# A change to a kernel

A Trainium2 kernel in raw Bass. Each change is traced through the code before it is run; then its result is given, and at the end why.

## The inputs

From the reference program:

~~~python
D_MODEL = 1024
BATCH = 1
SEQ = 256
DEPTH = 2
HEAD_DIM = 64
N_HEADS = D_MODEL // HEAD_DIM
N_KV_GROUPS = 2
HEADS_PER_GROUP = N_HEADS // N_KV_GROUPS
KV_DIM = N_KV_GROUPS * HEAD_DIM
CMP_BLOCK = 32
CMP_STRIDE = 16
CMP_HIDDEN = 256
SEL_BLOCK = 64
N_SELECT = 16
WINDOW = 512
Q_BLOCK = 128
SEL_FORCE = 100.0
ROPE_THETA = 10000.0
SCALE = HEAD_DIM ** -0.5
LRU_WIDTH = D_MODEL
LRU_HEADS = 16
LRU_BLOCK = LRU_WIDTH // LRU_HEADS
LRU_C = 8.0
CONV_WIDTH = 4
SSM_INNER = D_MODEL
SSM_HEAD_DIM = 64
SSM_HEADS = SSM_INNER // SSM_HEAD_DIM
SSM_GROUPS = 2
SSM_STATE = 128
SSM_CHUNK = 128
SSM_CONV_DIM = SSM_INNER + 2 * SSM_GROUPS * SSM_STATE
PEER_HEADS = 8
PEER_KEYS = 128
PEER_EXPERTS = PEER_KEYS * PEER_KEYS
PEER_QUERY_DIM = 256
PEER_HALF = PEER_QUERY_DIM // 2
PEER_TOPK = 16
PEER_CHUNK = 128
N_BRANCH = 3
IN_COLS = sum(IN_SIZES)
EPS = 1e-6
NEG = -1e30
kernel_name = 'hybrid_nsa_rglru_ssd_peer'
~~~

The reference program's inputs, by name, type and shape:

~~~text
x: float32 [1, 256, 1024]
positions: int32 [1, 256]
mix_norm_g: float32 [2, 1024]
w_in: float32 [2, 1024, 9536]
q_norm_g: float32 [2, 64]
k_norm_g: float32 [2, 64]
cmp_pe_k: float32 [2, 32, 64]
cmp_pe_v: float32 [2, 32, 64]
cmp_k_w1: float32 [2, 2048, 256]
cmp_k_w2: float32 [2, 256, 64]
cmp_v_w1: float32 [2, 2048, 256]
cmp_v_w2: float32 [2, 256, 64]
lru_conv_w: float32 [2, 4, 1024]
lru_conv_b: float32 [2, 1024]
lru_w_r: float32 [2, 16, 64, 64]
lru_b_r: float32 [2, 1024]
lru_w_i: float32 [2, 16, 64, 64]
lru_b_i: float32 [2, 1024]
lru_lambda: float32 [2, 1024]
ssm_conv_w: float32 [2, 4, 1536]
ssm_conv_b: float32 [2, 1536]
ssm_dt_bias: float32 [2, 16]
ssm_a_log: float32 [2, 16]
ssm_d: float32 [2, 16]
ssm_norm_g: float32 [2, 1024]
w_branch: float32 [2, 3, 1024, 1024]
w_out: float32 [2, 1024, 1024]
ffn_norm_g: float32 [2, 1024]
peer_w_q: float32 [2, 1024, 2048]
peer_sub_keys: float32 [2, 8, 2, 128, 128]
peer_u: float32 [2, 16384, 1024]
peer_v: float32 [2, 16384, 1024]
~~~

## The kernel

This version passes the check below. Parts that the changes do not touch are left out, as marked.

~~~python
from contextlib import ExitStack
import numpy as np
import concourse.bass as bass
from concourse import mybir
ALU = mybir.AluOpType
ACT = mybir.ActivationFunctionType
F32 = mybir.dt.float32
I32 = mybir.dt.int32
U32 = mybir.dt.uint32
F32R = mybir.dt.float32r
AX = mybir.AxisListType.X
P = 128
D = 1024
S = 256
L = 2
NT = S // P
KT = D // P
DH = 64
G = 2
# ... lines 20 to 25 stand in the diff
HALF = DH // 2
FX = 12
CONV = 4
PAD = CONV - 1
SH = 16
PH = 8
TOPK = 16
NKEY = 128
KV0, KV1, Q0, LX0, W1K, W1V, XBC0, LG0, MG0, Z0 = 0, 1, 2, 4, 6, 7, 8, 11, 13, 19
BR0, OUT0, PQ0 = 21, 27, 29
GROUPS = 33
PIECES = 2 * GROUPS
WCOL = 2048
RING = 4
HIS = 3
FIRST = 2
UNSPLIT = range(2 * W1K, 2 * XBC0)
# ... lines 43 to 56 left out
C_ID, C_UP, C_STRICT, C_CAUSAL, C_CMPB, C_CMPM, C_INV, C_IOTA, C_HEAD, CONSTS = (
# ... lines 58 to 66 left out
XR = 4
# ... lines 68 to 97 left out
def constants():
# ... lines 99 to 104 left out
    for t in range(NT):
        end = 16 * np.arange(NCMP)[None, :] + 31
        ok = end <= k + t * P
        c[:, C_CMPB + 16 * t:C_CMPB + 16 * t + NCMP] = np.where(ok, 0, NEG)
        c[:, C_CMPM + 16 * t:C_CMPM + 16 * t + NCMP] = ok
# ... lines 110 to 126 left out
def times(ap, n):
    return ap.unsqueeze(1).to_broadcast([ap.shape[0], n, ap.shape[1]])
def trunk(nc, x_in, pos_tok, pos_row, const, wstream, small, rows, mix_row, ffn_row, subkeys, xstream, out):
    V, A, PE, PO = nc.vector, nc.scalar, nc.tensor, nc.gpsimd
    with ExitStack() as ctx:
# ... lines 132 to 135 left out
        bank = [ctx.enter_context(nc.psum_tensor(f"bank{i}", [P, 512], F32)) for i in range(8)]
        cst = sb("cst", [P, CONSTS])
        ident = cst[:, C_ID:C_ID + P]
# ... lines 139 to 153 left out
        loaded = [sem(f"weights_loaded_{i}") for i in range(RING)]
# ... lines 155 to 159 left out
        s_proj, s_evac = sem("unit_multiplied"), sem("unit_taken")
# ... lines 161 to 174 left out
        s_ch, s_chg, s_cht, s_chtev = (sem("cmp_hidden"), sem("cmp_gelu"), sem("cmp_hidden_turned"),
                                       sem("cmp_hiddenT_taken"))
        s_blk = sem("cmp_blocks")
# ... lines 178 to 211 left out
        def layer_programs(layer):
# ... lines 213 to 216 left out
            def past(s):
                return layer * PER_LAYER[s.name]
            wide = ExitStack()
            ring = sb("ring", [P, RING, WCOL], F32, wide)
# ... lines 221 to 226 left out
            def load(sp, u):
                if u >= RING + FIRST:
                    sp.wait_ge(s_proj, past(s_proj) + u - RING + 1)
                elif layer:
                    sp.wait_ge(s_xu, past(s_xu))
                sp.dma_start(ring[:, u % RING], wstream[layer * PIECES + u]).then_inc(loaded[u % RING], 16)
# ... lines 233 to 238 left out
            def arrived(eng, u):
                if u < FIRST:
                    eng.wait_ge(s_first[u], past(s_first[u]) + 16)
                else:
                    eng.wait_ge(loaded[u % RING], past(loaded[u % RING]) + 16 * (u // RING + (u % RING >= FIRST)))
            def split_hi(act, u):
# ... lines 245 to 247 left out
                if nth(u) >= HIS + FIRST:
                    act.wait_ge(s_proj, past(s_proj) + piece(nth(u) - HIS) + 1)
                w, hi, _ = parts(u)
                A.activation(hi, w, ACT.Copy).then_inc(s_hi, 1)
            def split_lo(dve, u):
                if u >= PIECES:
                    return
                dve.wait_ge(s_hi, past(s_hi) + nth(u) + 1)
                w, hi, lo = parts(u)
                V.tensor_tensor(lo, w, hi.bitcast(F32), ALU.subtract).then_inc(s_lo, 1)
# ... lines 258 to 265 left out
            def token_half(pe, u, t, src, o, cols=256, merging=False):
                w = is_split(pe, u)
                for k in range(KT):
                    if merging and k % 2 == 0:
                        pe.wait_ge(s_op, past(s_op) + k // 2 + 1)
                    mm = three_passes(o, [a[:, k, t * P:(t + 1) * P] for a in src], [a[:, k, 0:cols] for a in w],
                                      k == 0, k == KT - 1)
                return mm
            def token_unit(pe, u, src, o, cols=256):
                for t in range(NT):
                    mm = token_half(pe, u, t, src, o[:, t * cols:(t + 1) * cols], cols)
                mm.then_inc(s_proj, 1)
            def feature_half(pe, u, f, src, o):
                w = is_split(pe, u)
                for k in range(KT):
                    mm = three_passes(o, [a[:, k, f * P:(f + 1) * P] for a in w], [a[:, k, :] for a in src],
                                      k == 0, k == KT - 1)
                return mm
            def feature_unit(pe, u, src, o):
                for f in range(2):
                    mm = feature_half(pe, u, f, src, o[:, f * S:(f + 1) * S])
                mm.then_inc(s_proj, 1)
            feat = (featH, featL)
            mix = ExitStack()
            with mix:
# ... lines 291 to 299 left out
                row = sb("row", [P, ROWS], F32, mix)
# ... lines 301 to 337 left out
                with mid:
                    kT = sb("kT", [P, 2, S], F32, mid)
                    vcmp = sb("vcmp", [8 * NCMP, 4, G, DH], F32, mid)
                    kcmpT = sb("kcmpT", [P, NCMP], F32, mid)
# ... lines 342 to 345 left out
                    kst = sb("kst", [NCMP, 4], F32, mid)
                    xc_flat = xcT[:].rearrange("p f s -> p (f s)")
                    flat = xbcT[:].rearrange("p f s -> p (f s)")
                    lx_free = lxT[:].rearrange("p f s -> p (f s)")
                    q_flat = qT[:].rearrange("p f s -> p (f s)")
                    kv_flat = tok_kv[:].rearrange("p t c -> p (t c)")
# ... lines 352 to 359 stand in the diff
                    shifted = big[:, 5120:6144].rearrange("p (j b q w) -> p j b q w", j=2, b=2, q=8)
                    a_sq = xb_flat[:, 2048:3072].rearrange("p (f s) -> p f s", f=HALF_LRU)
                    yaT = tok_q[:].rearrange("p t d -> p (t d)").rearrange("p (f s) -> p f s", f=KT)
                    sc = tok_z[:].rearrange("p t d -> p (t d)").rearrange("p (b j k) -> p b j k", b=2, j=4)
                    pTk = (lx_free[:, 0:1024].rearrange("p (b c) -> p b c", b=2),
                           flat[:, 0:1024].rearrange("p (b c) -> p b c", b=2))
                    pc = lx_free[:, 1024:1024 + 16 * NCMP].rearrange("p (h c) -> p h c", h=16)
                    pcT = lx_free[0:8 * NCMP, 1280:1792].rearrange("p (t c) -> p t c", t=NT)
# ... lines 368 to 372 left out
                    au = xb_flat[:, 0:1024].rearrange("p (b h l) -> p b h l", b=2, h=4)
                    dec = xb_flat[:, 1024:2048].rearrange("p (b h l) -> p b h l", b=2, h=4)
# ... lines 375 to 382 left out
                    LX, XBC, LG, MG, Z = 2 * LX0, 2 * XBC0, 2 * LG0, 2 * MG0, 2 * Z0
# ... lines 384 to 390 left out
                    def place(u):
                        if u < UNSPLIT.start:
                            return u
                        if u < XBC + 5:
                            return u - 4
                        if u == XBC + 5:
# ... lines 397 to 402 left out
                    SUMS, XS, BTOK, TAKEN = 38, 39, 43, 48
# ... lines 404 to 428 left out
                    def mixer_tensor(pe):
                        def turned(t):
                            for h in range(2):
                                pe.wait_ge(s_nrm, past(s_nrm) + 2 * t + h + 1)
                                for j in range(4):
                                    tr = PE.transpose(bank[4 + 2 * t + h][:, j * P:(j + 1) * P],
                                                      normed[:, t, (4 * h + j) * P:(4 * h + j + 1) * P], ident)
                                tr.then_inc(s_nt, 1)
# ... lines 437 to 444 left out
                        for u in range(FIRST):
                            token_half(pe, u, 1, feat, bank[u][:, 256:512]).then_inc(s_proj, 1)
# ... lines 447 to 455 left out
                        def kv_turned(t):
                            pe.wait_ge(s_krope, past(s_krope) + t + 1)
                            for j, c in enumerate((0, 128, 256, VC)):
                                tr = PE.transpose(bank[4 + t][:, j * P:(j + 1) * P], tok_kv[:, t, c:c + P], ident)
                            tr.then_inc(s_kvt, 1)
                        def q_turned(n):
# ... lines 462 to 467 left out
                            for j in range(4):
                                c = (4 * h + j) * P
                                tr = PE.transpose(bank[4 + h][:, j * P:(j + 1) * P], tok_q[:, t, c:c + P], ident)
                            tr.then_inc(s_qt, 1)
                        for u in range(FIRST, LX + 3):
                            unit(u)
# ... lines 474 to 494 stand in the diff
                        unit(XBC + 1)
                        pe.wait_ge(s_chtev, past(s_chtev) + 1)
                        for g in range(G):
                            for k in range(2):
                                PE.matmul(bank[6][0:NCMP, g * DH:(g + 1) * DH], chT[:, k, g * 16:g * 16 + NCMP], w2[:, 0, k, :],
                                          start=(k == 0), stop=(k == 1))
                        for g in range(G):
                            for k in range(2):
                                mm = PE.matmul(bank[6][0:8 * NCMP, (2 + g) * DH:(3 + g) * DH],
                                               chV[:, k, g].rearrange("p r c -> p (r c)"), w2[:, 1, k, :],
                                               start=(k == 0), stop=(k == 1))
                        mm.then_inc(s_co, 1)
                        unit(XBC + 2)
                        pe.wait_ge(s_ckn, past(s_ckn) + 1)
                        PE.transpose(bank[7][:, 0:NCMP], ck[:], ident[0:NCMP, 0:NCMP]).then_inc(s_ckt, 1)
                        unit(XBC + 3)
                        pe.wait_ge(s_qtev, past(s_qtev) + 4)
                        pe.wait_ge(s_cktev, past(s_cktev) + 1)
                        def cmp_scores(t):
# ... lines 514 to 517 left out
                            for i in range(NP):
                                for g in range(G):
                                    mm = PE.matmul(bank[2 + g][:, i * 16:i * 16 + NCMP], qT[g * DH:(g + 1) * DH, i, t * P:(t + 1) * P],
                                                   kcmpT[g * DH:(g + 1) * DH, :], start=True, stop=True)
                            mm.then_inc(s_cs, 1)
                        def scores(n):
# ... lines 524 to 529 left out
                            for b in range(2):
                                for g in range(G):
                                    mm = PE.matmul(bank[2 + g][:, b * nk:(b + 1) * nk],
                                                   qT[g * DH:(g + 1) * DH, i, t * P:(t + 1) * P],
                                                   kT[g * DH:(g + 1) * DH, b, 0:nk], start=True, stop=True)
                            mm.then_inc(s_sc, 1)
                        def turn(n):
# ... lines 537 to 544 left out
                            for k in range(t + 1):
                                for j in range(4):
                                    tr = PE.transpose(bank[4 + k][:, j * P:(j + 1) * P], sc[:, n % 2, j, k * P:(k + 1) * P], ident)
                            if i == 0:
# ... lines 549 to 551 left out
                                for h in range(2):
                                    tr = PE.transpose(bank[7][0:8 * NCMP, h * P:(h + 1) * P],
                                                      pc[:, 8 * h:8 * h + 8, :].rearrange("p h c -> p (h c)"), ident)
                            tr.then_inc(s_pt, 1)
                        def attend(n):
# ... lines 557 to 565 left out
                            for b, c in enumerate((VS, VW)):
                                for k in range(t + 1):
                                    for g in range(G):
                                        PE.matmul(o[g], tok_kv[:, k, c + g * DH:c + (g + 1) * DH],
                                                  pTk[k][:, n % 2, (2 * g + b) * P:(2 * g + b + 1) * P],
                                                  start=b == 0 and k == 0, stop=False)
                            for g in range(G):
                                mm = PE.matmul(o[g], vcmp[:, i % 4, g, :], pcT[:, t, i // 4 * P:(i // 4 + 1) * P],
                                               start=False, stop=True)
                            mm.then_inc(s_y, 1)
                        def lru_gates(pair):
                            pe.wait_ge(s_conv, past(s_conv) + pair // 2 + 1)
                            for f in (2 * pair, 2 * pair + 1):
# ... lines 579 to 582 left out
                                for j in range(2):
                                    mm = PE.matmul(lru_bank(f)[:, j * S:(j + 1) * S], w_lru[:, j, f, :], xcT[:, f, :],
                                                   start=True, stop=True)
                                mm.then_inc(s_lg, 1)
                        def xs_turned(n):
# ... lines 588 to 590 left out
                            for j in range(4):
                                tr = PE.transpose(bank_of(XS + n)[:, j * P:(j + 1) * P], xbcC[:, 4 * h + j, c * P:(c + 1) * P], ident)
                            tr.then_inc(s_xt, 1)
# ... lines 594 to 600 left out
                        for n in range(1, len(units) + 1):
# ... lines 602 to 608 left out
                            elif n == SUMS_AT:
                                room(SUMS)
                                for c in range(NT):
                                    PE.matmul(bank_of(SUMS)[:, 2 * c * SH:(2 * c + 1) * SH], upper, adt[:, c, :], start=True, stop=True)
                                    mm = PE.matmul(bank_of(SUMS)[:, (2 * c + 1) * SH:(2 * c + 2) * SH], strict, adt[:, c, :],
                                                   start=True, stop=True)
                                mm.then_inc(s_sd, 1)
                                for j in range(2):
                                    xs_turned(j)
                            else:
# ... lines 619 to 621 left out
                                for g in range(G):
                                    tr = PE.transpose(bank_of(BTOK)[:, g * P:(g + 1) * P], xbcC[:, 8 + g, 0:P], ident)
                                tr.then_inc(s_xt, 1)
# ... lines 625 to 637 left out
                        for c in range(NT):
                            for g in range(G):
                                mm = PE.matmul(bank[7][:, (2 * c + g) * P:(2 * c + g + 1) * P],
                                               xbcC[:, 8 + g, c * P:(c + 1) * P], xbcC[:, 10 + g, c * P:(c + 1) * P],
                                               start=True, stop=True)
                        mm.then_inc(s_cb, 1)
# ... lines 644 to 655 left out
                        def ssd_y(n):
# ... lines 657 to 663 left out
                            for j in range(4):
                                h = 4 * q + j
                                mm = PE.matmul(bank[4 + g][:, (h % 8) * DH:(h % 8 + 1) * DH], dec[:, n % 2, j, :],
                                               xdt[:, c, h * DH:(h + 1) * DH], start=True, stop=True)
                            mm.then_inc(s_yd, 1)
                        def gated_turned(n):
# ... lines 670 to 673 left out
                            for j in range(4):
                                tr = PE.transpose(bank[2 + h][:, j * P:(j + 1) * P],
                                                  tok_z[:, t, (4 * h + j) * P:(4 * h + j + 1) * P], ident)
                            tr.then_inc(s_zt, 1)
# ... lines 678 to 690 left out
                        for g in range(G):
                            PE.matmul(bank[g][:], xbcC[:, 10 + g, P:S], s0[:, g, :], start=True, stop=True).then_inc(s_yo, 1)
# ... lines 693 to 706 left out
                    def mixer_scalar(act):
# ... lines 708 to 710 left out
                        for t in range(NT):
# ... lines 712 to 719 left out
                            for h in range(2):
                                act.wait_ge(s_nt, past(s_nt) + 2 * t + h + 1)
                                A.activation(featH[:, 4 * h:4 * h + 4, t * P:(t + 1) * P],
                                             bank[4 + 2 * t + h][:].rearrange("p (f s) -> p f s", f=4), ACT.Copy).then_inc(s_fh, 1)
# ... lines 724 to 727 left out
                        def take(u, dst, cols=256):
                            act.wait_ge(s_proj, past(s_proj) + u + 1)
                            A.activation(dst, bank_of(place(u))[:, 0:2 * cols].rearrange("p (f s) -> p f s", f=2),
                                         ACT.Copy).then_inc(s_evac, 1)
                        def next_hi(u):
                            split_hi(act, piece(nth(u) + HIS))
                        def filler(u):
                            if u < LG:
                                dst = xbcT[:, 2 * (u - XBC):2 * (u - XBC) + 2, PAD:]
# ... lines 737 to 771 left out
                        for t in range(NT):
                            act.wait_ge(s_kvt, past(s_kvt) + t + 1)
                            for j, c in enumerate((0, 3)):
                                for g in range(G):
                                    src = bank[4 + t][g * DH:(g + 1) * DH, c * P:(c + 1) * P]
                                    A.activation(cT[0:DH, j, g, t * P:(t + 1) * P], src, ACT.Copy)
                                    if t == 0:
                                        A.activation(cT[DH:P, j, g, 0:P - 1], src[:, 1:P], ACT.Copy)
                                    else:
                                        A.activation(cT[DH:P, j, g, P - 1:S - 1], src, ACT.Copy)
                            A.activation(kT[:, :, t * P:(t + 1) * P],
                                         bank[4 + t][:, P:3 * P].rearrange("p (b s) -> p b s", b=2),
                                         ACT.Copy).then_inc(s_kvtev, 1)
                        take(LX + 3, lxT[:, 6:8, PAD:])
                        A.activation(gsig[:], tok_kv[:, :, GATE:GATE + 48], ACT.Sigmoid).then_inc(s_sig, 1)
# ... lines 787 to 800 stand in the diff
                        A.activation(kst[:, 0:2], kst[:, 0:2], ACT.Sqrt, scale=1 / DH).then_inc(s_ckrt, 1)
                        filler(XBC + 2)
                        act.wait_ge(s_ckt, past(s_ckt) + 1)
                        A.activation(kcmpT[:], bank[7][:, 0:NCMP], ACT.Copy).then_inc(s_cktev, 1)
                        filler(XBC + 3)
                        def exps(n):
# ... lines 807 to 813 left out
                        def take_turned(n):
# ... lines 815 to 817 left out
                            A.activation(pTk[0][:, n % 2, :], bank[4][:], ACT.Copy).then_inc(s_ptev_a, 1)
                            t, i = units[n]
                            if i == 0:
                                A.activation(pcT[:, t, :], bank[7][0:8 * NCMP, 0:2 * P], ACT.Copy).then_inc(s_pcev, 1)
# ... lines 822 to 833 left out
                        def lru_exp(half):
                            act.wait_ge(s_la, past(s_la) + half + 1)
# ... lines 836 to 838 left out
                        def lru_root(half):
                            act.wait_ge(s_lm, past(s_lm) + half + 1)
                            A.activation(gate_r[:], gate_r[:], ACT.Sqrt).then_inc(s_lsq, 1)
                        def take_xs(n):
                            c, h = n // 2, n % 2
                            act.wait_ge(s_xt, past(s_xt) + n + 1)
                            A.activation(xs_tok[:, c, h * 512:(h + 1) * 512], bank_of(XS + n)[:], ACT.Copy).then_inc(s_evac, 1)
                        cmp_exp(0)
                        filler(XBC + 4)
                        exps(0)
                        lru_sigmoid(0)
                        filler(XBC + 5)
                        exps(1)
                        lru_sigmoid(1)
                        for n in range(1, len(units) + 1):
# ... lines 854 to 867 left out
                            else:
# ... lines 869 to 871 left out
                                A.activation(b_tok[:], bank_of(BTOK)[:, 0:2 * P].rearrange("p (g n) -> p g n", g=G), ACT.Copy
                                             ).then_inc(s_evac, 1)
                            for half, at in enumerate(LRU_AT):
                                if n == at + 1:
                                    lru_exp(half)
                                elif n == at + 2:
                                    lru_root(half)
                            if n == NP + 1:
                                act.wait_ge(s_evac, past(s_evac) + place(LG + 3) + 1)
                                A.activation(lgT[:], lgT[:], ACT.Gelu_apprx_tanh).then_inc(s_lgg, 1)
# ... lines 882 to 899 left out
                        A.activation(yaH[:], yaT, ACT.Copy).then_inc(s_y0, 1)
                        take_z(0)
                        for g in range(G):
                            act.wait_ge(s_s0, past(s_s0) + g + 1)
                            A.activation(s0[:, g, :], bank[4 + g][:], ACT.Copy).then_inc(s_s0ev, 1)
# ... lines 905 to 913 left out
                        A.activation(lgH[:], lgT[:], ACT.Copy).then_inc(s_y0, 1)
# ... lines 915 to 989 left out
                    def mixer_vector(dve):
# ... lines 991 to 999 left out
                        def feat_lo(t):
                            for h in range(2):
                                at = (slice(None), slice(4 * h, 4 * h + 4), slice(t * P, (t + 1) * P))
                                dve.wait_ge(s_fh, past(s_fh) + 2 * t + h + 1)
                                V.tensor_tensor(featL[at], bank[4 + 2 * t + h][:].rearrange("p (f s) -> p f s", f=4),
                                                featH[at].bitcast(F32), ALU.subtract).then_inc(s_ntev, 1)
# ... lines 1006 to 1027 left out
                        def head_squares(src, nh, at, squares):
                            a = scr_a[:, 0:nh * DH].rearrange("p (h d) -> p h d", h=nh)
                            v = src.rearrange("p (h d) -> p h d", h=nh)
                            ss = st[:, at:at + nh]
# ... lines 1032 to 1036 left out
                        def head_norm_rope(src, nh, at, gain, root, done, t, between=None):
# ... lines 1038 to 1040 left out
                            ss = st[:, at:at + nh]
# ... lines 1042 to 1044 left out
                            dch.link(V.tensor_tensor(v, v, times(gain, nh), ALU.mult))
                            if between is not None:
                                split_lo(dve, between)
                            dch.add(V.tensor_tensor(a, v, times(rope_c[:, t, :], nh), ALU.mult))
                            dch.add(V.tensor_tensor(b[:, :, 0:HALF], v[:, :, HALF:DH],
                                                    times(rope_s[:, t, 0:HALF], nh), ALU.mult))
                            dch.link(V.tensor_tensor(b[:, :, HALF:DH], v[:, :, 0:HALF],
                                                     times(rope_s[:, t, HALF:DH], nh), ALU.mult))
# ... lines 1053 to 1080 left out
                        dch.add(V.scalar_tensor_tensor(adt[:], dt, -1.0, times(expa[:], NT), ALU.mult, ALU.mult))
                        dve.wait_ge(s_evac, past(s_evac) + 8)
                        for t in range(NT):
                            head_squares(tok_q[:, t, :], 16, 20 + 16 * t, s_qr)
                            if t == 0:
                                split_lo(dve, 10)
                        def q_rope(t, between=None):
# ... lines 1088 to 1096 stand in the diff
                        def conv_step(k, dst, src, n, w, b, tiles):
                            for f in tiles:
                                wk = w[:, k * n + f:k * n + f + 1]
                                if k == 0:
                                    ins = V.tensor_scalar(dst[:, f, :], src[:, f, 0:S], wk, b[:, f:f + 1], ALU.mult, ALU.add)
                                else:
# ... lines 1103 to 1106 left out
                        def lru_conv(k, half):
                            conv_step(k, xcT, lxT, KT, vec("conv_w"), vec("conv_b"), range(HALF_LRU * half, HALF_LRU * (half + 1)))
# ... lines 1109 to 1112 left out
                        def q_taken(n):
                            t, h = n // 2, n % 2
                            dve.wait_ge(s_qt, past(s_qt) + n + 1)
                            V.tensor_copy(qT[:, 4 * h:4 * h + 4, t * P:(t + 1) * P],
                                          bank[4 + h][:].rearrange("p (f s) -> p f s", f=4)).then_inc(s_qtev, 1)
# ... lines 1118 to 1124 stand in the diff
                        lru_conv(1, 1)
                        split_lo(dve, XBC + 1)
                        q_taken(2)
                        q_taken(3)
                        lru_conv(2, 1)
                        split_lo(dve, XBC + 2)
                        lru_conv(3, 1)
                        dve.wait_ge(s_co, past(s_co) + 1)
                        own = cst[0:8 * NCMP, C_HEAD:C_HEAD + 8].rearrange("p (a g) -> p a g", g=G)
                        for g in range(G):
                            dch.add(V.tensor_tensor(vcmp[:, :, g, :], times(bank[6][0:8 * NCMP, (2 + g) * DH:(3 + g) * DH], 4),
                                                    over(own[:, :, g], DH), ALU.mult))
                        dch.link(V.tensor_copy(ck[:], bank[6][0:NCMP, 0:P]))
# ... lines 1138 to 1145 left out
                        V.tensor_tensor(ckv, ckv, times(row[0:NCMP, ROW_KG:ROW_KG + DH], G), ALU.mult).then_inc(s_ckn, 1)
                        split_lo(dve, XBC + 3)
                        pcv = pc
                        def cmp_max(t):
# ... lines 1150 to 1153 left out
                            for g in range(G):
                                V.scalar_tensor_tensor(pg[:, :, g, :],
                                                       bank[2 + g][:, 0:P].rearrange("p (i c) -> p i c", i=NP)[:, :, 0:NCMP],
                                                       SCALE, times(cst[:, C_CMPB + 16 * t:C_CMPB + 16 * t + NCMP], NP),
# ... lines 1158 to 1160 left out
                            V.tensor_tensor(pcv, pcv, over(cst2[:, 0, :], NCMP), ALU.subtract).then_inc(s_cand, 1)
                        def cmp_probs(t):
# ... lines 1163 to 1167 left out
                            dch.link(V.tensor_tensor(pcv, pcv, over(cst2[:, 2, :], NCMP), ALU.mult))
                            V.tensor_tensor(pcv, pcv, times(cst[:, C_CMPM + 16 * t:C_CMPM + 16 * t + NCMP], 2 * NP),
                                            ALU.mult).then_inc(s_cp, 1)
                        def row_max(n):
# ... lines 1172 to 1177 left out
                            for g in range(G):
                                V.scalar_tensor_tensor(sc[:, n % 2, 2 * g:2 * g + 2, 0:nk],
                                                       bank[2 + g][:, 0:2 * nk].rearrange("p (b k) -> p b k", b=2),
                                                       SCALE, times(mask, 2), ALU.mult, ALU.add).then_inc(s_sctk, 1)
# ... lines 1182 to 1204 left out
                        def lru_log(half):
                            dve.wait_ge(s_evac, past(s_evac) + lru_place(HALF_LRU * half + HALF_LRU - 1) + 1)
# ... lines 1207 to 1212 left out
                        def lru_mult(half):
                            dve.wait_ge(s_lexp, past(s_lexp) + half + 1)
                            dch.link(V.scalar_tensor_tensor(gate_r[:], a_sq[:], 1.0, gate_r[:], ALU.add, ALU.mult))
                            V.tensor_scalar(gate_r[:], gate_r[:], 1e-30, None, ALU.max).then_inc(s_lm, 1)
                        def lru_scan(half):
                            dve.wait_ge(s_lsq, past(s_lsq) + half + 1)
# ... lines 1219 to 1294 left out
                        def gate_branch(n):
                            dve.wait_ge(s_proj, past(s_proj) + BU + n + 1)
# ... lines 1297 to 1299 left out
                        def decayed(n):
                            c, q = n // 4, n % 4
                            dve.wait_ge(s_dec, past(s_dec) + n + 1)
                            V.tensor_tensor(dec[:, n % 2], dec[:, n % 2], times(cbm[:, c, q // 2, :], 4), ALU.mult).then_inc(s_m, 1)
# ... lines 1304 to 1327 left out
                        def turned_split(n):
                            t, h = n // 2, n % 2
                            at = (slice(None), slice(4 * h, 4 * h + 4), slice(t * P, (t + 1) * P))
# ... lines 1331 to 1399 left out
            def x_load(sp, m):
                if m >= XR:
                    sp.wait_ge(s_xu, past(s_xu) + m - XR + 1)
                else:
                    sp.wait_ge(s_proj, past(s_proj) + PIECES - 4 + m // 2 + 1)
                sp.dma_start(xr[:, m % XR], xstream[layer * (2 * NKEY) + m]).then_inc(s_xl[m % XR], 16)
            def x_hi(act, m):
# ... lines 1407 to 1411 left out
                A.activation(xr_hi[:, m % XR], xr[:, m % XR], ACT.Copy).then_inc(s_xhi, 1)
# ... lines 1413 to 1418 left out
            with ffn:
# ... lines 1420 to 1423 left out
                with ExitStack() as tmp:
# ... lines 1425 to 1437 left out
                    def ffn_scalar(act):
                        split_hi(act, OU + 3)
                        A.activation(st[:, 62:63], eps[:], ACT.Sqrt)
                        for t in range(NT):
# ... lines 1442 to 1446 left out
                            for h in range(2):
                                act.wait_ge(s_ht, past(s_ht) + 2 * t + h + 1)
                                A.activation(featH[:, 4 * h:4 * h + 4, t * P:(t + 1) * P],
                                             bank[4 + 2 * t + h][:].rearrange("p (f s) -> p f s", f=4), ACT.Copy).then_inc(s_fhh, 1)
                            split_hi(act, QU + 1 + t)
                        for n in range(8):
                            act.wait_ge(s_proj, past(s_proj) + QU + n + 1)
                            A.activation(qpT[:, 2 * n:2 * n + 2, :],
                                         bank[(QU + n) % 4][:].rearrange("p (f s) -> p f s", f=2), ACT.Copy).then_inc(s_evac, 1)
# ... lines 1456 to 1460 left out
                        for n in range(8):
                            act.wait_ge(s_ps, past(s_ps) + n + 1)
                            A.activation(s_key[:, n // 4, 4 * (n % 4):4 * (n % 4) + 4, :],
                                         bank[6 + n % 2][:].rearrange("p (f s) -> p f s", f=4), ACT.Copy).then_inc(s_psev, 1)
# ... lines 1465 to 1467 left out
                    def ffn_vector(dve):
# ... lines 1469 to 1483 left out
                        def feat_lo(t):
                            for h in range(2):
                                at = (slice(None), slice(4 * h, 4 * h + 4), slice(t * P, (t + 1) * P))
                                dve.wait_ge(s_fhh, past(s_fhh) + 2 * t + h + 1)
                                V.tensor_tensor(featL[at], bank[4 + 2 * t + h][:].rearrange("p (f s) -> p f s", f=4),
                                                featH[at].bitcast(F32), ALU.subtract).then_inc(s_htev, 1)
                        dve.wait_ge(s_hrow, past(s_hrow) + 16)
                        normed_h(0)
                        dve.wait_ge(s_proj, past(s_proj) + OU + 2)
# ... lines 1493 to 1495 left out
                        dve.wait_ge(s_proj, past(s_proj) + OU + 4)
# ... lines 1497 to 1503 left out
                    def ffn_tensor(pe):
                        def turned_h(t):
                            for h in range(2):
                                pe.wait_ge(s_hn, past(s_hn) + 2 * t + h + 1)
                                for j in range(4):
                                    tr = PE.transpose(bank[4 + 2 * t + h][:, j * P:(j + 1) * P],
                                                      h_tok[:, t, (4 * h + j) * P:(4 * h + j + 1) * P], ident)
                                tr.then_inc(s_ht, 1)
# ... lines 1512 to 1515 left out
                        out_half(0, 1).then_inc(s_proj, 1)
                        for n in range(1, 4):
                            out_half(n, 0).then_inc(s_outh, 1)
                        for n in range(1, 4):
                            if n == 3:
                                turned_h(0)
                            out_half(n, 1).then_inc(s_proj, 1)
# ... lines 1523 to 1530 left out
                        for n in range(8):
# ... lines 1532 to 1534 left out
                            for j in range(4):
                                hx = 4 * (n % 4) + j
                                mm = PE.matmul(bank[6 + n % 2][:, j * P:(j + 1) * P], qpT[:, hx, t * P:(t + 1) * P],
                                               subk[:, hx, :], start=True, stop=True)
                            mm.then_inc(s_ps, 1)
            wide.close()
            with ExitStack() as tmp:
# ... lines 1542 to 1567 left out
                GBANKS = 3
# ... lines 1569 to 1603 left out
                def expert_tensor(pe):
                    def u_unit(m):
# ... lines 1606 to 1615 left out
                        for k in range(KT):
                            mm = three_passes(b, [a[:, k, :] for a in w], [a[:, k, :] for a in feat],
                                              k == 0, k == KT - 1)
                        mm.then_inc(s_xu, 1)
                    for m in range(EARLY):
                        u_unit(m)
                        if m == EARLY - 7:
                            pe.wait_ge(s_chosen, past(s_chosen) + 1)
                            for t in range(NT):
                                for j in range(3):
                                    tr = PE.transpose(bank[t][:, j * P:(j + 1) * P], sel[:, t, j, :], ident)
                                tr.then_inc(s_gt, 1)
                    for g in range(GT):
# ... lines 1629 to 1635 left out
                        for j in range(GB):
                            mm = PE.matmul(bank[g % GBANKS][:, j * P:(j + 1) * P], hots(g)[:, 0, j, :], hots(g)[:, 1, j, :],
                                           start=True, stop=True)
                        mm.then_inc(s_gates, 1)
# ... lines 1640 to 1645 left out
                    def value(i, t):
# ... lines 1647 to 1651 left out
                        for p, w, first_one, last in ((ph, xr_hi, True, False), (ph, xr_lo, False, False), (pl, xr_hi, False, True)):
                            for h in range(2):
                                mm = PE.matmul(bank[2 * t + h][:], p, w[:, m % XR, h * 512:(h + 1) * 512],
# ... lines 1655 to 1659 left out
                    for i in range(NKEY - TAIL, NKEY):
                        mm = value(i, 0)
                    mm.then_inc(s_vsum, 1)
                    for i in range(NKEY - TAIL, NKEY):
                        value(i, 1).then_inc(s_xu, 1)
                def expert_scalar(act):
                    def pair(m):
                        return ubank(m)[:].rearrange("p (i s) -> p i s", i=2)
                    def activations(m):
                        act.wait_ge(s_xu, past(s_xu) + m + 1)
                        A.activation(acts[:, m - 1:m + 1, :], pair(m), ACT.Gelu_apprx_tanh).then_inc(s_uev, 1)
# ... lines 1671 to 1678 left out
                    def weighted(g):
                        act.wait_ge(s_hot, past(s_hot) + g + 1)
                        h1, s = hots(g)[:, 0, GB - 1, :], GB * g + GB - 1
                        A.activation(h1, h1, ACT.Copy, scale=choice[:, 2, s:s + 1]).then_inc(s_wa, 1)
# ... lines 1683 to 1695 left out
                    for g in range(GT + LAG):
# ... lines 1697 to 1700 left out
                        if g >= LAG:
                            act.wait_ge(s_gev_v, past(s_gev_v) + g - LAG + 1)
                            a, b = spread(g - LAG, slice(EARLY + 2 * multiplied(g - LAG), NKEY))
                            A.activation(a, b, ACT.Copy).then_inc(s_gev_a, 1)
# ... lines 1705 to 1707 left out
                    def p_hi_pair(r):
                        if r < NKEY // 2:
# ... lines 1710 to 1713 left out
                            A.activation(p_hi[:, pslot(r)], acts[:, 2 * r:2 * r + 2, :], ACT.Copy).then_inc(s_phi, 1)
# ... lines 1715 to 1860 left out
            programs.append({
# ... lines 1862 to 1900 left out
def _tiles(w):
    k, n = w.shape
    return w.reshape(k // P, P, n).transpose(1, 0, 2).reshape(P, -1)
def _vectors(v):
    return v.reshape(-1, P).T
def _layout(a):
# ... lines 1907 to 1913 left out
    stream = np.zeros((L, PIECES, P, WCOL), np.float32)
    small = np.zeros((L, P, SMALL), np.float32)
    rows = np.zeros((L, ROWS), np.float32)
    for l in range(L):
        w = a["w_in"][l]
        def put(g, cols):
            for h in range(2):
                c = cols[:, 256 * h:256 * (h + 1)]
                stream[l, 2 * g + h].reshape(P, KT, 256)[:, :, 0:c.shape[1]] = _tiles(c).reshape(P, KT, -1)
        put(KV0, w[:, np.concatenate([kv[0], kv[2], kv[4], kv[1]])])
        put(KV1, w[:, np.concatenate([kv[3], kv[5], ag, dt + np.arange(SH)])])
        for g in range(2):
            put(Q0 + g, w[:, q_cols[512 * g:512 * (g + 1)]])
            put(LX0 + g, w[:, lx + 512 * g:lx + 512 * (g + 1)])
# ... lines 1928 to 1935 stand in the diff
            put(MG0 + (g - 3) % 6, w[:, mg + 512 * g:mg + 512 * (g + 1)])
            wb = a["w_branch"][l, g // 2]
            if g < 2:
                wb = wb[q_cols]
            put(BR0 + g, wb[:, 512 * (g % 2):512 * (g % 2 + 1)])
# ... lines 1941 to 1958 left out
        small[l, :, VEC + LRU_W:] = np.concatenate([_tiles(a["cmp_k_w2"][l]), _tiles(a["cmp_v_w2"][l])], 1)
# ... lines 1960 to 1964 left out
    return {
        "x": a["x"].reshape(S, D), "pos_tok": a["positions"].reshape(NT, P).T, "pos_row": a["positions"].reshape(S),
        "const": constants(), "wstream": stream.reshape(L * PIECES, P, WCOL), "small": small, "rows": rows,
        "mix_row": a["mix_norm_g"], "ffn_row": a["ffn_norm_g"], "subkeys": sk, "xstream": xs.reshape(L * 2 * NKEY, P, D),
    }
def kernel(**inputs):
# ... lines 1971 to 1974 left out
    for name, a in _layout({k: np.asarray(v) for k, v in inputs.items()}).items():
        a = np.ascontiguousarray(a)
        arrays[f"in_{name}"] = a
        args.append(nc.dram_tensor(f"in_{name}", a.shape, mybir.dt.from_np(a.dtype), kind="ExternalInput").ap())
# ... lines 1979 to 1982 left out
~~~

## The check

Each version is built for the chip and then run in the instruction-level simulator with its race detector on. The run must end, and the outputs must be finite and agree with the reference within bounds. A version can fail by a data race, a semaphore race, a deadlock, NaN or inf, wrong values, a read of memory that it has not written, or a refusal by the build. The simulator fills memory that was never written with NaN and refuses most reads of bytes that still belong to an earlier tile.

## Change 1, to the kernel above

~~~diff
--- before.py
+++ after.py
@@ -20,6 +20,7 @@
 NP = 8
 NCMP = 15
 CROWS = 31
+CHAT = (slice(0, 31), slice(32, 63))
 EPS = 1e-6
 SCALE = DH ** -0.5
 NEG = -1e30
@@ -352,8 +353,8 @@
                     xb_flat = xbcC[:].rearrange("p f s -> p (f s)")
                     cT = xb_flat[:, 0:1024].rearrange("p (j g s) -> p j g s", j=2, g=G)
                     blocks = xb_flat[:, 0:1024].rearrange("p (j s) -> p j s", j=2)
-                    chid = xb_flat[0:CROWS, 1024:1536]
-                    chT = xb_flat[:, 1536:1536 + 4 * CROWS].rearrange("p (j c) -> p j c", j=4)
+                    chid = [xb_flat[at, 1024:1024 + S] for at in CHAT]
+                    chT = xb_flat[:, 1536:1536 + 2 * CROWS].rearrange("p (k c) -> p k c", k=2)
                     chV = xb_flat[:, 2048:2048 + 4 * 8 * NCMP].rearrange("p (k g r c) -> p k g r c", k=2, g=G, r=8)
                     ck = xb_flat[0:NCMP, 1664:1792]
                     cksq = xb_flat[0:NCMP, 1792:1920]
@@ -474,21 +475,28 @@
                         for t in range(NT):
                             kv_turned(t)
                         unit(LX + 3)
-                        for u in UNSPLIT:
-                            j, half = divmod(u - UNSPLIT.start, 2)
-                            pe.wait_ge(s_blk, past(s_blk) + u - UNSPLIT.start + 1)
-                            arrived(pe, u)
-                            w1 = ring[:, u % RING].rearrange("p (l c) -> p l c", l=8)
+                        for half in range(2):
+                            w1 = []
+                            for j in range(2):
+                                u = UNSPLIT.start + 2 * half + j
+                                pe.wait_ge(s_blk, past(s_blk) + 2 * half + j + 1)
+                                arrived(pe, u)
+                                w1.append(ring[:, u % RING].rearrange("p (l c) -> p l c", l=8))
                             for r in range(8):
-                                mm = PE.matmul(bank[7][0:CROWS, j * S:(j + 1) * S], shifted[:, j, half, r, half:half + CROWS],
-                                               w1[:, r, :], start=(half == 0 and r == 0), stop=(half == 1 and r == 7))
-                            mm.then_inc(s_proj, 1)
+                                for j in range(2):
+                                    mm = PE.matmul(bank[7][CHAT[j], 0:S],
+                                                   shifted[:, j, half, r, half:half + CROWS], w1[j][:, r, :],
+                                                   start=(half == 0 and r == 0), stop=(half == 1 and r == 7))
+                                    if r == 7:
+                                        mm.then_inc(s_proj, 1)
                         for n in range(2):
                             q_turned(n)
                         unit(XBC)
                         pe.wait_ge(s_chg, past(s_chg) + 1)
-                        for j in range(4):
-                            tr = PE.transpose(bank[7][:, j * CROWS:(j + 1) * CROWS], chid[:, j * P:(j + 1) * P], ident[0:CROWS, 0:CROWS])
+                        for j in range(2):
+                            for k in range(2):
+                                tr = PE.transpose(bank[7 - j][:, k * CROWS:(k + 1) * CROWS],
+                                                  chid[j][:, k * P:(k + 1) * P], ident[CHAT[j], CHAT[j]])
                         tr.then_inc(s_cht, 1)
                         for n in range(2, 4):
                             q_turned(n)
@@ -787,14 +795,16 @@
                         for n in range(HIS):
                             split_hi(act, XBC + n)
                         act.wait_ge(s_proj, past(s_proj) + UNSPLIT.stop)
-                        A.activation(chid[:], bank[7][0:CROWS, :], ACT.Gelu_apprx_tanh).then_inc(s_chg, 1)
+                        for j in range(2):
+                            ge = A.activation(chid[j], bank[7][CHAT[j], 0:S], ACT.Gelu_apprx_tanh)
+                        ge.then_inc(s_chg, 1)
                         filler(XBC)
                         act.wait_ge(s_cht, past(s_cht) + 1)
-                        A.activation(chT[:], bank[7][:, 0:4 * CROWS].rearrange("p (j c) -> p j c", j=4), ACT.Copy)
+                        A.activation(chT[:], bank[7][:, 0:2 * CROWS].rearrange("p (k c) -> p k c", k=2), ACT.Copy)
                         for k in range(2):
                             for g in range(G):
-                                at = (2 + k) * CROWS + 16 * g
-                                rep = A.activation(chV[:, k, g], times(bank[7][:, at:at + NCMP], 8), ACT.Copy)
+                                at = k * CROWS + 16 * g
+                                rep = A.activation(chV[:, k, g], times(bank[6][:, at:at + NCMP], 8), ACT.Copy)
                         rep.then_inc(s_chtev, 1)
                         filler(XBC + 1)
                         act.wait_ge(s_cksq, past(s_cksq) + 1)
@@ -1088,9 +1098,9 @@
                             head_norm_rope(tok_q[:, t, :], 16, 20 + 16 * t, row[:, ROW_QG:ROW_QG + DH], s_qrt, s_qrope, t, between)
                         q_rope(0, 11)
                         dve.wait_ge(s_kvtev, past(s_kvtev) + 2)
-                        for j in range(2):
-                            tokens = blocks[:, j].rearrange("p (w q r) -> p q w r", w=32, q=8)[:, :, :, 0]
-                            for b in range(2):
+                        for b in range(2):
+                            for j in range(2):
+                                tokens = blocks[:, j].rearrange("p (w q r) -> p q w r", w=32, q=8)[:, :, :, 0]
                                 at = 16 * j + 8 * b
                                 V.tensor_tensor(shifted[:, j, b], tokens, over(vec("pe")[:, at:at + 8], 32), ALU.add).then_inc(s_blk, 1)
                         q_rope(1)
@@ -1118,7 +1128,8 @@
                         dve.wait_ge(s_evac, past(s_evac) + 12)
                         for k in range(CONV):
                             lru_conv(k, 0)
-                        split_lo(dve, XBC)
+                            if k == 1:
+                                split_lo(dve, XBC)
                         q_taken(0)
                         q_taken(1)
                         lru_conv(0, 1)
@@ -1928,8 +1939,8 @@
             put(LG0 + g, w[:, lg + 512 * g:lg + 512 * (g + 1)])
             put(Z0 + g, w[:, z + 512 * g:z + 512 * (g + 1)])
             put(OUT0 + g, a["w_out"][l][:, 512 * g:512 * (g + 1)])
-            stream[l, 2 * W1K + g] = _tiles(a["cmp_k_w1"][l][1024 * g:1024 * (g + 1)])
-            stream[l, 2 * W1V + g] = _tiles(a["cmp_v_w1"][l][1024 * g:1024 * (g + 1)])
+            stream[l, 2 * W1K + 2 * g] = _tiles(a["cmp_k_w1"][l][1024 * g:1024 * (g + 1)])
+            stream[l, 2 * W1K + 2 * g + 1] = _tiles(a["cmp_v_w1"][l][1024 * g:1024 * (g + 1)])
         for g in range(3):
             put(XBC0 + g, w[:, xbc + 512 * g:xbc + 512 * (g + 1)])
         for g in range(6):
~~~

### Trace

1. The hunks in order.
   - `CHAT = (slice(0, 31), slice(32, 63))`: new partition ranges.
   - `chid` becomes two blocks in columns 1024:1280 of `xb_flat`; `chT` shrinks to columns 1536:1598.
   - PE hidden matmuls: half outer, r next, j inner, into `bank[7][CHAT[j], 0:S]`; touches `s_blk`, `loaded`, `s_proj` and ring slots.
   - PE transposes: key goes to bank 7, value to bank 6, with `ident[CHAT[j], CHAT[j]]`.
   - ACT: two Gelus with `s_chg` on the second; `chT` from bank 7, `chV` from bank 6.
   - DVE block loop: b outer, j inner, `s_blk`.
   - DVE `split_lo(dve, XBC)` moves to after `k == 1`.
   - Host: w1 pieces are reordered in `stream`.

2. Piece order. `W1K` = 6 and `W1V` = 7, so `UNSPLIT` is 12..15 and XBC is 16. The host writes `2 * W1K + 2 * g` for keys (12, 14) and `+ 1` for values (13, 15). On the PE, `u = UNSPLIT.start + 2 * half + j` gives 12 = key half 0, 13 = value half 0, 14 = key half 1, 15 = value half 1. Both agree, and no other printed `put` targets groups 6 or 7.

3. `s_blk`. DVE increments follow (b,j) = (0,0), (0,1), (1,0), (1,1), giving 1, 2, 3, 4. The PE waits for `2 * half + j + 1`: 1 and 2 before half 0, 3 and 4 before half 1. The block waited for is `shifted[:, j, half]` each time. The bias offset `16 * j + 8 * b` is unchanged per block, and `tokens` is recomputed inside the j loop. The counts match.

4. Can holding two pieces at once starve the ring? Pieces 12, 13, 14, 15 use slots 0, 1, 2, 3. Load 13 waits for s_proj 10, load 14 for 11, load 15 for 12, and all are met once `unit(LX + 3)` (u = 11) is done. None needs a hidden matmul. `arrived` waits for each piece on its own slot semaphore.

5. Is a slot overwritten early? Load 16 takes slot 0 at s_proj 13. That increment is on the j = 0 matmul at r = 7, the last reader of piece 12. Value 14 comes from j = 1 at r = 7, the last reader of piece 13, and releases slot 1. Half 1 gives 15 and 16 likewise. Matmuls complete in program order by the Trainium skill's TensorE page, so each count covers its predecessors. There are still four increments, and the Gelu's wait for `UNSPLIT.stop` = 16 covers both groups.

6. Accumulation in bank 7. Two groups are now open together: the j = 0 start at half 0, r = 0 is followed by the j = 1 start. Does the second clear the first's bits? The PSUM page of the Trainium skill says a first matmul clears its bank only on the 32-partition quadrants it writes, and that groups in different quadrants are independent. Output j = 0 covers partitions 0..30 (quadrant 0) and j = 1 covers 32..62 (quadrant 1). The starts cannot touch each other. At r = 3 both add; at half 1, r = 7 both stop. Each output is 256 fp32, 1 KiB, inside one bank.

7. Operand legality of these matmuls. The stationary operand is [128, 31], starting at partition 0; the moving operand is [128, 256]. The output start 32 selects column tile 32, and 31 columns fit in it. The column tiles share all rows, so this is not the forbidden different-row-tile case. The window `half:half + CROWS` ends at 32 of 32 for half 1, in bounds.

8. Gelu. Input and output partitions coincide, 0:31 and 32:63, both starting on a quadrant. Columns 1024:1280 of partitions 32..62 are newly used. The old `chid` used the same columns on partitions 0..30, so a 128-partition user of them already had to be ordered against `chid`. The printed neighbours `cT` and `blocks` end at 1024, `chT` starts at 1536, `ck` at 1664 and `chV` at 2048. `dec` covers 1024:2048 on all partitions, but the old chid and chT were under it too. `s_chg` sits on the second Gelu, and ScalarE is strict FIFO, so the first is earlier.

9. Transposes. For j = 1, `chid[1]` starts at partition 32 and so does `ident[32:63, 32:63]`. That block is a diagonal block of the identity, hence a 31 by 31 identity. An off-diagonal block would have given zeros, but the two slices are equal. The output is [128, 31] at columns 0 or 31. Row tile 0 writes bank 7 and row tile 32 writes bank 6, so no two row tiles write one bank, which the skill would count as a collision. The bank 7 overwrite follows the `s_chg` wait.

10. Is bank 6 free then? Its earlier printed use is `turned(1)` with h = 0, writing `bank[4 + 2 * t + h]` = 6, read by ACT into featH and by DVE into featL with `s_ntev`. Projection halves for t = 1 multiply those features, and units 0..11 plus `unit(XBC)` come before the transposes. The Gelu needs s_proj 16, later than units 0..11. `kv_turned` and `q_turned` use banks 4 and 5. Where `bank_of` maps units is in lines left out, but the old code wrote bank 6 with w2 matmuls after `unit(XBC + 1)`. The remaining question is whether a unit ending just earlier sits there. The FFN's `QU` units use `% 4`; no printed line puts a unit in bank 6. This stays a small residue.

11. Bank 6 afterwards. ACT waits for `s_cht`, on the last j = 1 transpose, then reads bank 6 at `k * 31 + 16 * g`. The largest range is 47..61, inside 62 written columns. `rep.then_inc(s_chtev, 1)` follows the last read. The PE waits for `s_chtev` before the w2 matmuls write bank 6, with `start=(k == 0)` clearing any bits left. `q_turned(2..3)` and `unit(XBC + 1)` between them use banks other than 6 as far as printed.

12. Meaning of `chT` and `chV`. `chT[:, k, g*16:...]` is read with k in 0..1, which the new two-block view holds, from key hidden columns k*128. `chV[:, k, g]` takes value hidden block k. Old blocks 2 and 3 held the same value data. Values agree, and each group adds in the same r and half order as before.

13. `split_lo(dve, XBC)` now runs before `lru_conv(2, 0)`. It waits for `s_hi` of XBC. ACT issues that after `take(LX + 3)`, whose evac the DVE already awaited, and needs piece 16, so s_proj 13. That needs pieces 12 and 13 and `s_blk` 1 and 2, all incremented before `q_rope(1)`. Nothing there waits for a later DVE instruction, so there is no cycle. ACT then reaches piece 18 by s_proj 15, also free of the DVE.

14. Does the insertion break a same-engine dependency in the convolution? The wait scheme of `conv_step` is in lines left out. Yet `lru_conv(1, 1)`, `split_lo(dve, XBC + 1)`, copies, `lru_conv(2, 1)` shows a split standing inside the steps of one half. The split touches ring and lo buffers, not `xcT`, and its position relative to other `split_lo` calls is unchanged, so `s_lo` counts stay in order.

15. Weighing. Ring, semaphore, quadrant and layout traces all close. The riskiest new access is the transpose of values into bank 6; it is closed behind by `pe.wait_ge(s_chtev, past(s_chtev) + 1)` and ahead by the feature dependencies of the units. Next is the interleaved accumulation in bank 7, closed by the quadrants of `CHAT`. The forecast is that the version passes, with a small remainder for unseen bank use.

Verdict before the run: it passes the check (chance of passing: 88 in 100).

### Result

The version passed the check. It also gave the right result on a Trainium2 chip.

## Why change 1 passed

A near version failed with a data race:

~~~text
PsumBankConflict: PSUM bank conflict (core 0): PE WRITE(bank7) and the earlier PE WRITE(bank7) both use PSUM bank 7, partitions 0-31, and nothing orders them: the earlier instruction is PE instruction #690 and engine PE is only synchronized with PE instructions through #632. PSUM collision: two Tensor Engine matmuls from different row tiles (stationary operands at SBUF partitions 0 and 32, tiling mode 32x128) write the same PSUM bank quadrant (partitions 0-127 and 0-127) without ordering. The PE array runs different row tiles of one tiling mode concurrently; on trn2 this is NRT error 1004 (PSUM_COLLISION) at 4 or more fp32 columns per matmul and silently wrong sums at 1-2 columns.
[cut]
~~~

From that version to this one:

~~~diff
--- before.py
+++ after.py
@@ -355,5 +355,5 @@
                     blocks = xb_flat[:, 0:1024].rearrange("p (j s) -> p j s", j=2)
                     chid = [xb_flat[at, 1024:1024 + S] for at in CHAT]
-                    chT = xb_flat[:, 1536:1536 + 4 * CROWS].rearrange("p (j c) -> p j c", j=4)
+                    chT = xb_flat[:, 1536:1536 + 2 * CROWS].rearrange("p (k c) -> p k c", k=2)
                     chV = xb_flat[:, 2048:2048 + 4 * 8 * NCMP].rearrange("p (k g r c) -> p k g r c", k=2, g=G, r=8)
                     ck = xb_flat[0:NCMP, 1664:1792]
@@ -496,5 +496,5 @@
                         for j in range(2):
                             for k in range(2):
-                                tr = PE.transpose(bank[7][:, (2 * j + k) * CROWS:(2 * j + k + 1) * CROWS],
+                                tr = PE.transpose(bank[7 - j][:, k * CROWS:(k + 1) * CROWS],
                                                   chid[j][:, k * P:(k + 1) * P], ident[CHAT[j], CHAT[j]])
                         tr.then_inc(s_cht, 1)
@@ -801,9 +801,9 @@
                         filler(XBC)
                         act.wait_ge(s_cht, past(s_cht) + 1)
-                        A.activation(chT[:], bank[7][:, 0:4 * CROWS].rearrange("p (j c) -> p j c", j=4), ACT.Copy)
+                        A.activation(chT[:], bank[7][:, 0:2 * CROWS].rearrange("p (k c) -> p k c", k=2), ACT.Copy)
                         for k in range(2):
                             for g in range(G):
-                                at = (2 + k) * CROWS + 16 * g
-                                rep = A.activation(chV[:, k, g], times(bank[7][:, at:at + NCMP], 8), ACT.Copy)
+                                at = k * CROWS + 16 * g
+                                rep = A.activation(chV[:, k, g], times(bank[6][:, at:at + NCMP], 8), ACT.Copy)
                         rep.then_inc(s_chtev, 1)
                         filler(XBC + 1)
~~~

The value hidden rows moved to partitions 32..62, so the four transposes now use two row tiles: `chid[0]` starts at partition 0 and `chid[1]` at 32. Each output covers all 128 partitions, and no semaphore wait stands between the two `j` trips. The TensorE page states that MATMULs start and complete in program order, but the PSUM page excepts different row tiles of one tiling mode: their writes may not meet in one bank and quadrant.

The near version sent both trips to `bank[7]`, at `(2 * j + k) * CROWS`, and the checker refused it. Its message names two matmuls with stationary operands at partitions 0 and 32, tiling mode 32x128, with PE synchronized only through #632 while the earlier write is #690. The pair is likely a `j = 0` and a `j = 1` transpose. Their columns are disjoint, which does not help, since the rule counts bank and quadrant. Each writes 31 columns, above the 4 at which the message gives error 1004.

Here `bank[7 - j]` gives each row tile its own bank, and ACT reads values from `bank[6]`. The wait on `s_chtev` keeps the later w2 matmuls off bank 6 until those reads end. The hidden matmuls may share bank 7: they contract all 128 rows and write different quadrants, through `CHAT`.

The trace in hindsight. The forecast was right. Step 9 decided it: "no two row tiles write one bank" is the point on which the near version failed. Step 6 gave the matching quadrant argument for the two open accumulation groups. Step 10 (which banks `bank_of` gives to units) and step 14 (the waits inside `conv_step`) rested on left-out lines, and step 8 inferred the ordering for `chid`'s new partitions 32..62 from the old buffer. The pass settles those doubts for the simulator, and the chip run gave the right result too. Step 15 rightly called the bank 6 transpose the riskiest access, but the lines it names there cover only its ordering before and after; the row-tile separation is `bank[7 - j]`.

To carry over. When a change moves a TensorE operand to another start partition, check whether matmuls or transposes from different row tiles of one tiling mode now write the same PSUM bank and quadrant with no wait or explicit drain between them; disjoint columns and the PE queue's order do not separate them.
